# A change to a kernel

A Trainium2 kernel in Tile. Each change is traced through the code before it is run; then its result is given, and at the end why.

## The inputs

From the reference program:

~~~python
D_MODEL = 1024
BATCH = 1
SEQ = 1024
DEPTH = 2
CHUNK = 64
POOL_WINDOWS = (2, 4, 8, 16)
POOL_GROUPS = len(POOL_WINDOWS)
D_POOL = D_MODEL // 2
POOL_GW = D_POOL // POOL_GROUPS
D_CONV = D_MODEL // 2
CONV_WIDTH = 31
D_IN_EVEN = D_POOL + 2 * D_CONV
D_MIX_EVEN = D_POOL + D_CONV
SGU_LEN = 2 * CHUNK
SGU_HEADS = 4
D_SGU = D_MODEL
SGU_HD = D_SGU // SGU_HEADS
D_FF = 2816
FFN_CONV_WIDTH = 3
N_EVEN = (DEPTH + 1) // 2
N_ODD = DEPTH // 2
EPS = 1e-6
kernel_name = "pool_conformer_sgu_convffn_hybrid"
_first_inputs = setup_inputs
~~~

The reference program's inputs, by name, type and shape:

~~~text
x: float32 [1, 1024, 1024]
ev_w_in: float32 [1, 1024, 1536]
ev_pool_w: float32 [1, 4, 128, 128]
ev_pool_scale: float32 [1, 512]
ev_conv_w: float32 [1, 31, 512]
ev_conv_b: float32 [1, 512]
ev_cn_g: float32 [1, 512]
ev_cn_b: float32 [1, 512]
ev_w_out: float32 [1, 1024, 1024]
od_w_in: float32 [1, 1024, 2048]
od_vn_g: float32 [1, 1024]
od_vn_b: float32 [1, 1024]
od_w_s: float32 [1, 4, 128, 128]
od_b_s: float32 [1, 4, 128]
od_w_out: float32 [1, 1024, 1024]
ffn_w_up: float32 [2, 1024, 5632]
ffn_conv_w: float32 [2, 3, 5632]
ffn_conv_b: float32 [2, 5632]
ffn_w_down: float32 [2, 2816, 1024]
mix_norm_g: float32 [2, 1024]
ffn_norm_g: float32 [2, 1024]
final_norm_g: float32 [1024]
~~~

## The kernel

This version passes the check below. Parts that the changes do not touch are left out, as marked.

~~~python
from contextlib import ExitStack, contextmanager, nullcontext
import numpy as np
import concourse.bass as bass
import concourse.tile as tile
from concourse import mybir
from concourse._compat import with_exitstack
from concourse.masks import make_identity
F32 = mybir.dt.float32
F32R = mybir.dt.float32r
BF16 = mybir.dt.bfloat16
AF = mybir.ActivationFunctionType
ALU = mybir.AluOpType
PSUM = bass.MemoryType.PSUM
P = 128
D = 1024
S = 1024
HS = S // 2
KT = D // P
DP = 512
WINDOWS = (2, 4, 8, 16)
CW = 31
DFF = 2816
NF = DFF // P
NB = 2
PAD = 32
NSIDE = (9, 6, 8, 12)
BUFS = {"wr": 2, "wh": 4}
FFN_BUFS = {"hl": 4, "raw": 2, "z": 3}
LEAD = 6
LN0 = (36, 10, 4)
LN1 = (8, 10, 5)
WARM = 9
N0LAG = (20, 33)
NORM_LAG = ((8, 10), (6, 5))
EPS = 1e-6
COLS = {}
_n = 0
for _name, _w in (
    ("mix_g", 2 * KT),
    ("ffn_g", 2 * KT),
    ("fin_g", KT),
# ... lines 42 to 47 left out
    ("vn_b", KT),
    ("fconv_w", 2 * 3 * 2 * NF),
    ("fconv_b", 2 * 2 * NF),
):
    COLS[_name] = _n
    _n += _w
NCOLS = _n
@with_exitstack
def trunk_kernel(ctx: ExitStack, tc: tile.TileContext, a: dict, out: bass.AP):
    nc = tc.nc
    xT, cols_d = a["xT"], a["cols"]
    const = ctx.enter_context(tc.tile_pool(name="const", bufs=1))
    xpool = ctx.enter_context(tc.tile_pool(name="xpool", bufs=1))
    actp = ctx.enter_context(tc.tile_pool(name="actp", bufs=28))
    npool = ctx.enter_context(tc.tile_pool(name="npool", bufs=2))
    tiny = ctx.enter_context(tc.tile_pool(name="tiny", bufs=2))
    weights = {t: ctx.enter_context(tc.tile_pool(name=t, bufs=n)) for t, n in BUFS.items()}
    now = {"turn": {}}
    @contextmanager
    def stage(name, psum):
        with (
            tc.tile_pool(name=name, bufs=1, reuse_waits="tile") as mp,
            tc.tile_pool(name=f"ps_{name}", bufs=psum, space=PSUM, reuse_waits="tile") as pp,
        ):
            now.update(mp=mp, pp=pp)
            yield mp
    def buf(tag, shape, dtype, name):
        return weights[tag].tile(shape, dtype, tag=tag, name=name)
    def ffn_buf(tag, dtype, name, own=None):
        if own is None and tag != "z":
            own = now["turn"][tag] = not now["turn"].get(tag, False)
        if own is False:
            return buf({"raw": "wr", "hl": "wh"}[tag], [P, 2, HS], dtype, name)
        return now["mp"].tile([P, 2, HS], dtype, tag=tag, name=name, bufs=FFN_BUFS[tag])
    def sooner(n):
        return tc.high_priority(offset=n)
    def ps(name):
        return now["pp"].tile([P, HS], F32, tag="pp", name=name)
    def ps2(name):
        return [ps(f"{name}_{h}") for h in range(2)]
    def width(h):
        return HS if h < 2 else HS // 2
    def half(h):
        lo = h * HS if h < 2 else HS + (h - 2) * HS // 2
        return slice(lo, lo + width(h))
    pend = []
    def later(n, fn):
        pend.append([n, fn])
    def tick(n=1):
        for p in pend:
            p[0] -= n
        while True:
            due = [p for p in pend if p[0] <= 0]
            if not due:
                return
            pend.remove(due[0])
            due[0][1]()
    zero = const.tile([P, HS], BF16, name="zero")
    nc.vector.memset(zero, 0.0)
    ident = const.tile([P, P], F32, name="ident")
    make_identity(nc, ident)
    ones = const.tile([P, 1], F32, name="ones")
    nc.vector.memset(ones, 1.0)
    mean_c = const.tile([P, 1], F32, name="mean_c")
    nc.vector.memset(mean_c, 1.0 / DP)
    mhalf = const.tile([P, 4], F32, name="mhalf")
    nc.vector.memset(mhalf, -0.5)
    inv_cnt = const.tile([P, 16], F32, name="inv_cnt")
    for t in range(16):
        nc.gpsimd.memset(inv_cnt[:, t : t + 1], 1.0 / (t + 1))
    table = const.tile([P, 1], F32, name="table")
    nc.scalar.activation(table, ones, AF.Sigmoid)
    g0 = const.tile([P, KT], F32, name="g0")
    nc.scalar.dma_start(g0, cols_d[:, COLS["mix_g"] : COLS["mix_g"] + KT])
    cols = const.tile([P, NCOLS], F32, name="cols")
    def col(name, i):
        c = COLS[name] + i
        return cols[:, c : c + 1]
    def split(src, H, L, leng=None):
        made = nc.scalar.copy(H, src)
        (leng or nc.gpsimd).tensor_tensor(L, src, H.bitcast(F32), op=ALU.subtract)
        return made
    def load_split(src_ap, shape, name, leng=None):
        raw = buf("wr", shape, F32, f"r_{name}")
        nc.sync.dma_start(raw, src_ap)
        H, L = [buf("wh", shape, F32R, f"{i}_{name}") for i in "HL"]
        split(raw, H, L, leng)
        return H, L
    def wtile(w_d, name, leng=None):
        return load_split(w_d, [P, KT, P], name, leng=leng)
    def mm3(outs, wH, wL, xs, first, last):
        for o, (xH, xL) in zip(outs, xs):
            nc.tensor.matmul(o, wH, xH, start=first, stop=False)
            nc.tensor.matmul(o, wH, xL, start=False, stop=False)
        for o, (xH, xL) in zip(outs, xs):
            nc.tensor.matmul(o, wL, xH, start=False, stop=last)
        tick(sum(o.shape[-1] for o in outs) / HS)
    def gemm_half(o, W, act, h, ks=range(KT)):
        for k in ks:
            mm3([o], W[0][:, k], W[1][:, k], [act[k][h]], k == 0, k == KT - 1)
    def gemm(W, act, name):
        pt = ps2(f"p_{name}")
        for k in range(KT):
            mm3(pt, W[0][:, k], W[1][:, k], act[k], k == 0, k == KT - 1)
        return pt
    def gemm_pair(Ws, act, name):
        pts = [[None, None] for _ in range(2)]
        for h in range(2):
            for i in range(2):
                pts[i][h] = ps(f"p_{name}{i}_{h}")
                gemm_half(pts[i][h], Ws[i], act, h)
        return pts
    def token_sums(st, srcs):
        for tb in range(srcs[0].shape[-1] // P):
            for i, s in enumerate(srcs):
                nc.tensor.matmul(
                    st[:, tb : tb + 1],
                    s[:, tb * P : (tb + 1) * P],
                    ones,
                    start=i == 0,
                    stop=i == len(srcs) - 1,
                )
    def rstd(st, n, scale, name):
        v = tiny.tile([P, n], F32, tag="v", name=f"v_{name}")
        nc.vector.tensor_scalar(v, st[:, :n], scale, EPS, op0=ALU.mult, op1=ALU.add)
        r = tiny.tile([P, n], F32, tag="r", name=f"r_{name}")
        nc.gpsimd.tensor_tensor(r, v, mhalf[:, :n], op=ALU.pow)
        return r
    def bcast(r, name):
        st = ps(f"bc_{name}")
        n = r.shape[-1]
        for tb in range(n):
            nc.tensor.matmul(
                st[:, tb * P : (tb + 1) * P],
                r[:, tb : tb + 1].broadcast_to([P, P]),
                ident,
                start=True,
                stop=True,
            )
        return st[:, : n * P]
    x = [xpool.tile([P, S], F32, name=f"x{k}") for k in range(KT)]
    class Norm:
        def __init__(self, gname, goff, name, pool=npool, tags=("acc", "sq")):
            self.g, self.off, self.name, self.pool, self.tags = gname, goff, name, pool, tags
            self.acc = [{} for _ in range(4)]
        def feed(self, k, h, eng=nc.vector):
            n = f"{self.name}{k}{h}"
            acc = self.acc[h]
            sq = self.pool.tile([P, width(h)], F32, tag=self.tags[eng in acc], name=f"sq_{n}", bufs=2)
            nc.scalar.activation(sq, x[k][:, half(h)], AF.Square)
            if eng in acc:
                eng.tensor_tensor(acc[eng], acc[eng], sq, op=ALU.add)
            else:
                acc[eng] = sq
        def apply(self, h, fn, d0, d1):
            n = f"{self.name}{h}"
            def stats():
                st = ps(f"st_{n}")
                token_sums(st, list(self.acc[h].values()))
                with sooner(300):
                    r = rstd(st, width(h) // P, 1.0 / D, n)
                later(d1, lambda: fn(h, bcast(r, n)))
            later(d0, stats)
        def to(self, act, pace):
            def fn(h, rb):
                def one(k):
                    hf = npool.tile([P, HS], F32, tag="hf", name=f"hf_{self.name}{k}{h}", bufs=3)
                    nc.vector.scalar_tensor_tensor(
                        hf, x[k][:, half(h)], col(self.g, self.off + k), rb, op0=ALU.mult, op1=ALU.mult
                    )
                    H, L = act_half(act, k, h)
                    split(hf, H, L, nc.vector if k % 2 == 0 else nc.gpsimd)
                for k in range(KT):
                    later(pace[h] * k, lambda k=k: one(k))
            return fn
    def new_act(n):
        return [[None, None] for _ in range(n)]
    def act_half(act, k, h):
        t = actp.tile([P, 2, HS], F32R, tag="act", name=f"act{k}{h}")
        act[k][h] = [t[:, i] for i in range(2)]
        return act[k][h]
    def out_proj(w_d, act, nxt, fin, name, order=range(KT)):
        for h in range(2):
            for m in range(KT):
                W = wtile(w_d[m], f"{name}{m}_{h}")
                o = ps(f"po_{name}{h}{m}")
                for i, k in enumerate(order):
                    mm3([o], W[0][:, k], W[1][:, k], [act[k][h]], i == 0, i == KT - 1)
                nc.vector.tensor_tensor(x[m][:, half(h)], o, x[m][:, half(h)], op=ALU.add)
                nxt.feed(m, h)
            nxt.apply(h, fin, *NORM_LAG[h])
    def put_set(sets, p, src, leng):
        t = actp.tile([P, 2, HS], F32R, tag="act", name="set")
        nc.scalar.copy(t[:, 0], src)
        leng.tensor_tensor(t[:, 1], src, t[:, 0].bitcast(F32), op=ALU.subtract)
        sets[p].append((t[:, 0], t[:, 1]))
    def new_sets():
        return {p: [] for p in range(1, 8)}
    def hf_tile(name):
        return npool.tile([P, HS], F32, tag="hf", name=name, bufs=3)
    def matmul3(o, H, L, xH, xL, first, last):
        nc.tensor.matmul(o, H, xH, start=first, stop=False, skip_group_check=True)
        nc.tensor.matmul(o, H, xL, start=False, stop=False, skip_group_check=True)
        nc.tensor.matmul(o, L, xH, start=False, stop=last, skip_group_check=True)
    def bank(tag, name):
        return now["pq"].tile([P, HS], F32, tag=tag, name=name)
    class Quad:
        def __init__(self, name, load, sets, evict):
            self.name, self.sets, self.evict = name, sets, evict
            self.load, self.a, self.sums = load, None, None
        def blocks(self, own=None):
            if self.a is None:
                self.a = self.load(own)
            return self.a
        def parts(self, src, name, own=None):
            t = ffn_buf("hl", F32R, f"w{name}_{self.name}", own)
            H, L = [t[:, i].rearrange("p (k c) -> p k c", c=P) for i in range(2)]
            nc.scalar.copy(H, src)
            nc.gpsimd.tensor_tensor(L, src, H.bitcast(F32), op=ALU.subtract)
            return H, L
        def operand(self, p):
            a11, a12, a21, a22 = self.blocks()
            if p == 5:
                s = ffn_buf("hl", F32, f"S_{self.name}")
                self.sums = [s[:, i].rearrange("p (k c) -> p k c", c=P) for i in range(2)]
                s1, s2 = self.sums
                nc.gpsimd.tensor_tensor(s1, a21, a22, op=ALU.add)
                nc.gpsimd.tensor_tensor(s2, s1, a11, op=ALU.subtract)
            if p == 7:
                s3, s4 = self.sums
                nc.gpsimd.tensor_tensor(s3, a11, a21, op=ALU.subtract)
                nc.gpsimd.tensor_tensor(s4, a12, s4, op=ALU.subtract)
            src = {1: a11, 2: a12, 4: a22}[p] if p in (1, 2, 4) else self.sums[{5: 0, 6: 1, 7: 0, 3: 1}[p]]
            return self.parts(src, p)
        def product(self, W, B, o, start):
            for k in range(4):
                matmul3(o, W[0][:, k], W[1][:, k], *B[k], start and k == 0, k == 3)
                tick()
        def copy_on(self, tag, src):
            o = bank(tag, f"{tag}_{self.name}")
            if (tag, now["primed"].get(tag, 0)) in (("qb", 0), ("qb", 1), ("qe", 0), ("qe", 1)):
                now["primed"][tag] = now["primed"].get(tag, 0) + 1
                nc.tensor.matmul(o, zero[:, :P], zero, start=True, stop=True)
            nc.scalar.copy(o, src)
            return o
        def step(self, p):
            W, B = self.operand(p), self.sets[p]
            if p == 1:
                self.qa = bank("qa", f"qa_{self.name}")
                self.product(W, B, self.qa, True)
                self.qb = self.copy_on("qb", self.qa)
            elif p == 5:
                self.qe = bank("qe", f"qe_{self.name}")
                self.product(W, B, self.qe, True)
                self.s5 = hf_tile(f"s5_{self.name}")
                nc.scalar.copy(self.s5, self.qe)
            elif p == 6:
                self.product(W, B, self.qb, False)
                nc.vector.tensor_tensor(self.qe, self.qb, self.s5, op=ALU.add)
            elif p == 2:
                self.product(W, B, self.qa, False)
                self.evict(0, 0, self.qa)
            elif p == 7:
                self.product(W, B, self.qb, False)
                c22 = ps(f"c22_{self.name}")
                nc.vector.tensor_tensor(c22, self.qb, self.s5, op=ALU.add)
                self.evict(1, 1, c22)
            elif p == 3:
                self.product(W, B, self.qe, False)
                self.evict(0, 1, self.qe)
            else:
                self.product(W, B, self.qb, False)
                self.evict(1, 0, self.qb)
        def ready(self, own):
            with sooner(1000 if own else 0):
                a = self.blocks(own)
                self.W = {i: self.parts(a[i], f"e{i}", own) for i in (0, 2, 1, 3)}
        def early(self):
            W, o = self.W, [None, None]
            self.on = [None, None]
            for part in range(2):
                o[part] = bank("qa", f"qa_{self.name}")
                self.product(W[2 * part], self.sets[1], o[part], True)
                with sooner(200):
                    self.on[part] = self.copy_on(("qb", "qe")[part], o[part])
            for part in range(2):
                self.product(W[2 * part + 1], self.sets[2], o[part], False)
                with sooner(200):
                    self.evict(part, 0, o[part])
        def late(self):
            for part in range(2):
                for i, p in enumerate((5, 3)):
                    self.product(self.W[2 * part + i], self.sets[p], self.on[part], False)
                with sooner(200):
                    self.evict(part, 1, self.on[part])
    def run_quads(quads, n_early):
        for i, q in enumerate(quads[:n_early]):
            q.ready(i == 0)
        for q in quads[:n_early]:
            q.early()
        for q in quads[:n_early]:
            q.late()
        n = len(quads)
        order = [(n_early, 1), (n_early, 5)]
        for i in range(n_early, n):
            order += [(i, 6), (i, 2), (i + 1, 1), (i, 7), (i, 3), (i + 1, 5), (i, 4)]
        for i, p in order:
            if i < n:
                quads[i].step(p)
    def first_sets(nxt, sets):
        b0, b1 = [], []
        n = nxt.name
        def minus(eng, o, one, two):
            eng.tensor_tensor(o, one, two, op=ALU.subtract)
        def others(k):
            last = k == 3
            b12, b22 = b1[k][:, 0], b1[k][:, 1]
            t1, b21 = b0[k][:, 0], b0[k][:, 1]
            minus(nc.vector, t1, b22, t1)
            put_set(sets, 6, t1, nc.vector)
            t4 = hf_tile(f"t4_{n}") if last else b21
            minus(nc.gpsimd, t4, b21, t1)
            put_set(sets, 4, t4, nc.gpsimd)
            t3 = hf_tile(f"t3_{n}") if last else b12
            minus(nc.gpsimd, t3, b22, b12)
            put_set(sets, 7, t3, nc.vector)
        def fn(h, rb):
            def norm(k, o):
                nc.vector.scalar_tensor_tensor(
                    o, x[k][:, half(h)], col(nxt.g, nxt.off + k), rb, op0=ALU.mult, op1=ALU.mult
                )
            for k in range(4):
                b = actp.tile([P, 2, HS], F32, tag="act", name=f"b{h}_{n}{k}")
                (b1 if h else b0).append(b)
                for i in range(2):
                    norm(k + 4 * i, b[:, i])
                if h == 0:
                    for i in range(2):
                        put_set(sets, 1 + i, b[:, i], (nc.vector, nc.gpsimd)[i])
                else:
                    put_set(sets, 3, b[:, 1], nc.gpsimd)
                    t1 = b0[k][:, 0]
                    minus(nc.vector, t1, b[:, 0], t1)
                    put_set(sets, 5, t1, nc.vector)
                    later(14 + 6 * k, lambda k=k: others(k))
        return fn
    NP = NF // 2
    EARLY = 2
    def up(layer, sets, hid_d):
        stores = []
        def load(j):
            def fn(own=None):
                raws = []
                for part in range(2):
                    r = ffn_buf("raw", F32, f"r_u{layer}_{part}_{j}", own)
                    r = r.rearrange("p i (k c) -> p (i k) c", c=P)
                    nc.sync.dma_start(r, a["w_up"][layer, part * NF + j])
                    raws.append(r)
                return raws[0][:, :4], raws[0][:, 4:], raws[1][:, :4], raws[1][:, 4:]
            return fn
        def evict(j):
            z, edge, done, kept = [None, None], [None, None], [], []
            def new_z(part):
                if part == 1 and j == EARLY - 1:
                    return [
                        npool.tile([P, HS], F32, tag="sq", name=f"z{part}{h}_{layer}_{j}", bufs=2) for h in range(2)
                    ]
                t = ffn_buf("z", F32, f"z{part}_{layer}_{j}")
                return [t[:, h] for h in range(2)] + [t]
            def fn(part, h, src):
                f = part * NF + j
                w = [col("fconv_w", (layer * 3 + i) * 2 * NF + f) for i in range(3)]
                b = col("fconv_b", layer * 2 * NF + f)
                if z[part] is None:
                    z[part] = new_z(part)
                o = z[part][h]
                nc.scalar.activation(o, src, AF.Identity, bias=b, scale=w[2])
                for s in (1, 2):
                    nc.vector.scalar_tensor_tensor(
                        o[:, s:], src[:, : HS - s], w[2 - s], o[:, s:], op0=ALU.mult, op1=ALU.add
                    )
                done.append((part, h))
                if h == 0:
                    edge[part] = src[:, HS - 2 :]
                    if (part, 1) not in done:
                        if not kept:
                            kept.append(tiny.tile([P, 2, 2], F32, tag="edge", name=f"edge{layer}_{j}", bufs=3))
                        e = kept[0][:, part]
                        nc.scalar.copy(e, edge[part])
                        edge[part] = e
                if (part, 0) in done and (part, 1) in done:
                    o, e = z[part][1], edge[part]
                    for i, c, t in ((0, 1, 1), (0, 0, 0), (1, 1, 0)):
                        oc = o[:, i : i + 1]
                        nc.scalar.activation(oc, e[:, c : c + 1], AF.Identity, bias=oc, scale=w[t])
                if len(done) == 4:
                    for h in range(2):
                        sg = ps(f"sg{layer}_{j}{h}")
                        nc.scalar.activation(sg, z[1][h], AF.Sigmoid)
                        nc.vector.tensor_tensor(sg, z[1][h], sg, op=ALU.mult)
                        nc.vector.tensor_tensor(z[0][h], z[0][h], sg, op=ALU.mult)
                    if j < NF - 2:
                        nc.sync.dma_start(hid_d[j], z[0][2])
                    else:
                        stores.append(lambda: nc.sync.dma_start(hid_d[j], z[0][2]))
            return fn
        run_quads([Quad(f"u{layer}_{j}", load(j), sets, evict(j)) for j in range(NF)], EARLY)
        return stores
    def down(layer, hid_d, nxt, fin, stores):
        A, B = [[None] * 4 for _ in range(2)]
        hid, two_raw, s2 = {}, {}, {}
        s3_d = [tc.dram_tile([P, HS], F32, name=f"s3_{layer}_{i}") for i in range(NP)]
        def hidden(i):
            if i not in hid:
                b = []
                for f in (2 * i, 2 * i + 1):
                    t = actp.tile([P, 2, HS], F32, tag="act", name=f"hid{layer}_{f}")
                    nc.sync.dma_start(t, hid_d[f])
                    b += [t[:, 1], t[:, 0]]
                hid[i] = b
            return hid[i]
        def raw(tag, srcs, name):
            t = ffn_buf(tag, F32, f"d{name}_{layer}")
            for k, src in enumerate(srcs):
                made = nc.sync.dma_start(t[:, k], src)
            return t, made
        def block(r, c, i):
            return a["w_down"][layer, r, c, i]
        def tt(eng, o, one, two, op=ALU.subtract):
            eng.tensor_tensor(o, one, two, op=op)
        def operand_w(p, i):
            if p in (1, 2, 4, 7):
                if i % 2 == 0:
                    ii = range(i, min(i + 2, NP))
                    srcs = [s3_d[k] if p == 7 else block(*{1: (0, 0), 2: (0, 1), 4: (1, 1)}[p], k) for k in ii]
                    two_raw[p], made = raw("raw", srcs, f"{p}_{i}")
                    if stores and i == 2:
                        with tc.issue_after(made.ins):
                            while stores:
                                stores.pop(0)()
                src = two_raw[p][:, i % 2]
            elif p == 5:
                t, _ = raw("raw", [block(1, 0, i), block(1, 1, i)], f"5_{i}")
                src = t[:, 0]
                tt(nc.gpsimd, src, src, t[:, 1], ALU.add)
            elif p == 6:
                t, _ = raw("raw", [block(0, 0, i), block(1, 0, i)], f"6_{i}")
                z, _ = raw("z", [block(1, 1, i), block(0, 1, i)], f"3_{i}")
                s3, src = t[:, 0], t[:, 1]
                tt(nc.gpsimd, s3, s3, src)
                nc.sync.dma_start(s3_d[i], s3)
                tt(nc.vector, src, z[:, 0], s3)
                s2[i] = z[:, 1], src
            else:
                src, s2_i = s2.pop(i)
                tt(nc.gpsimd, src, src, s2_i)
            t = ffn_buf("hl", F32R, f"w{p}_{layer}_{i}")
            nc.scalar.copy(t[:, 0], src)
            tt(nc.gpsimd, t[:, 1], src, t[:, 0].bitcast(F32))
            return t[:, 0], t[:, 1]
        def operand(p, i):
            b11, b12, b21, b22 = hidden(i)
            if p == 5:
                tt(nc.vector, b11, b12, b11)
            elif p == 6:
                tt(nc.vector, b11, b22, b11)
            elif p == 7:
                tt(nc.vector, b12, b22, b12)
            src = {1: b11, 5: b11, 6: b11, 3: b22, 7: b12, 2: b21, 4: b21}[p]
            s = {p: []}
            put_set(s, p, src, nc.vector)
            if p == 2:
                tt(nc.vector, b21, b21, b11)
            return s[p][0]
        def product(q, O, W, X, first, last):
            c = slice(q * P, (q + 1) * P)
            matmul3(O[q], W[0][:, c], W[1][:, c], *X, first, last)
            tick()
        def step(p, i):
            O, first = {1: (A, True), 6: (A, False), 7: (A, False), 5: (B, True), 3: (B, False), 2: (B, True)}[p]
            first = first and i == 0
            W, X = operand_w(p, i), operand(p, i)
            for q in range(4):
                if first:
                    tag = (("qa", "qa", "qb", "qb"), ("qe", "qe", "pp", "pp"))[O is B][q]
                    O[q] = ps(f"p{p}_{layer}_{q}") if tag == "pp" else bank(tag, f"p{p}_{layer}_{q}")
                product(q, O, W, X, first, i == NP - 1)
        def take(O, q, part, h, final=False):
            m = 2 * q + part
            xs = x[m][:, half(h)]
            with sooner(100):
                nc.vector.tensor_tensor(xs, O[q], xs, op=ALU.add)
                if final:
                    nxt.feed(m, h)
        def takes(O, part, h, final=False):
            for q in range(4):
                take(O, q, part, h, final)
        def two(p, r, after_p, after_r):
            for i in range(NP + 2):
                if i < NP:
                    step(p, i)
                    if i == NP - 1:
                        after_p()
                if i >= 2:
                    step(r, i - 2)
            after_r()
        def x12():
            takes(A, 0, 0)
        two(1, 5, lambda: takes(A, 0, 1), lambda: takes(B, 1, 0))
        two(6, 3, x12, lambda: takes(B, 0, 0, True))
        for i in range(NP):
            step(7, i)
        takes(A, 1, 0, True)
        for i in range(NP):
            step(2, i)
        takes(B, 0, 1, True)
        nxt.apply(0, fin, 5, 8)
        tail = NP - 3
        ops = []
        for i in range(NP):
            ops.append((operand_w(4, i), operand(4, i)))
            if i < tail:
                for q in range(4):
                    product(q, A, *ops[i], False, False)
        for q in range(4):
            for i in range(tail, NP):
                product(q, A, *ops[i], False, i == NP - 1)
            take(A, q, 1, 1, True)
        nxt.apply(1, fin, *NORM_LAG[1])
    def ffn(layer, sets, nxt, fin):
        hid_d = [tc.dram_tile([P, 2, HS], F32, name=f"hid{layer}_{j}") for j in range(NF)]
        with (
            tc.tile_pool(name=f"pq{layer}", bufs=2, space=PSUM, reuse_waits="tile") as pq,
            stage(f"ffn{layer}", 2),
        ):
            now.update(pq=pq, primed={})
            stores = up(layer, sets, hid_d)
            down(layer, hid_d, nxt, fin, stores)
            while pend and layer == NB - 1:
                tick()
    with stage("mix0", 8) as mp:
        pw = mp.tile([P, 4, P], F32, name="pw")
        gl = [mp.tile([P, PAD + S], F32, name=f"gl{c}") for c in range(4)]
        for c in range(4):
            nc.gpsimd.memset(gl[c][:, :PAD], 0.0)
        y = [[None, None] for _ in range(4)]
        def conv(c, h, acc):
            def src(k):
                o = PAD + h * HS - (CW - 1 - k)
                return gl[c][:, o : o + HS]
            def w(k):
                return col("conv_w", c * CW + k)
            n = f"{c}{h}"
            nc.scalar.activation(acc, src(CW - 1), AF.Identity, bias=col("conv_b", c), scale=w(CW - 1))
            side = None
            for k in range(NSIDE[c]):
                pr = mp.tile([P, HS], F32, tag="pr" if k else "side", name=f"pr{n}_{k}", bufs=2)
                nc.scalar.activation(pr, src(k), AF.Copy, scale=w(k))
                if side is None:
                    side = pr
                else:
                    nc.gpsimd.tensor_tensor(side, side, pr, op=ALU.add)
            for k in range(CW - 2, NSIDE[c] - 1, -1):
                yield nc.vector.scalar_tensor_tensor(acc, src(k), w(k), acc, op0=ALU.mult, op1=ALU.add)
            if h == 0:
                y[c][0] = mp.tile([P, HS], F32, tag="y", name=f"y{c}0", bufs=4)
            else:
                y[c][1] = gl[c][:, PAD + HS :]
            nc.vector.tensor_tensor(y[c][h], acc, side, op=ALU.add)
        def convs(a_, b_, lead=0):
            runs = [conv(*i, ps("pc%d%d" % i)) for i in (a_, b_)]
            for step in range(lead):
                ins = next(runs[0])
            with tc.issue_after(ins.ins) if lead else nullcontext():
                while runs:
                    runs = [r for r in runs if next(r, None) is not None]
        n0 = [Norm("mix_g", 0, "n0"), Norm("mix_g", 0, "n0", mp, ("side", "pr"))]
        h0 = new_act(KT)
        rb = [mp.tile([P, HS], F32, tag="y", name=f"rb{h}", bufs=4) for h in range(2)]
        warm = ps("warm")
        for i in range(WARM):
            nc.tensor.matmul(warm[:, :P], ident, ident, start=True, stop=True)
        first = []
        for h in range(2):
            src = a["ev_in"][4 + 4 * h]
            raw = buf("wr", [P, KT, P], F32, f"r_first{h}")
            W = [buf("wh", [P, KT, P], F32R, f"{i}_first{h}") for i in "HL"]
            first.append(W)
            step = 4 if h else 2
            for lo in range(0, KT, step):
                ks = slice(lo, lo + step)
                nc.sync.dma_start(raw[:, ks], src[:, ks])
                last_split = split(raw[:, ks], W[0][:, ks], W[1][:, ks], nc.vector)
                if not h:
                    for k in range(lo, lo + step):
                        nc.sync.dma_start(x[k][:, half(0)], xT[k * P : (k + 1) * P, half(0)])
            if h:
                for k in range(KT):
                    nc.sync.dma_start(x[k][:, half(1)], xT[k * P : (k + 1) * P, half(1)])
        nc.scalar.dma_start(cols, cols_d)
        nc.sync.dma_start(pw, a["pool_w"].rearrange("g c d -> c g d"))
        for h in range(2):
            for k in range(KT):
                xk, g = x[k][:, half(h)], g0[:, k : k + 1]
                H, L = act_half(h0, k, h)
                made = nc.scalar.activation(H, xk, AF.Copy, scale=g)
                nc.vector.scalar_tensor_tensor(L, xk, g, H.bitcast(F32), op0=ALU.mult, op1=ALU.subtract)
        p0 = []
        def have_rb(h, p):
            nc.scalar.copy(rb[h], p)
            if h == 1:
                glu(0, *p0)
        for h in range(2):
            with tc.issue_after((made if h else last_split).ins):
                for k in range(KT):
                    n0[h].feed(k, h, nc.gpsimd if k % 2 and not h else nc.vector)
            n0[h].apply(h, have_rb, N0LAG[h], 3)
        def w_in(f):
            return wtile(a["ev_in"][f], f"win{f}")
        def glu(c, pv, pg):
            for h in range(2):
                g = gl[c][:, PAD + h * HS : PAD + (h + 1) * HS]
                nc.vector.tensor_tensor(g, pg[h], rb[h], op=ALU.mult)
                nc.scalar.activation(g, g, AF.Sigmoid)
                (nc.gpsimd if c else nc.vector).tensor_tensor(g, g, rb[h], op=ALU.mult)
                nc.vector.tensor_tensor(g, pv[h], g, op=ALU.mult)
        def val_gate(c):
            pv, pg = [gemm(w_in(f), h0, f"vg{f}") for f in (4 + c, 8 + c)]
            glu(c, pv, pg)
        ya = [None] * 4
        def pool_group(g, delay):
# ... lines 679 to 681 left out
            pa = actp.tile([P, S], F32, tag="act", name=f"pa{g}")
            for h in range(2):
                u = npool.tile([P, n], F32, tag="hf", name=f"u{g}{h}", bufs=3)
# ... lines 685 to 690 left out
                while width < w:
                    t = npool.tile([P, n], F32, tag="acc", name=f"s{g}{h}_{width}")
# ... lines 693 to 701 left out
            def mix():
                pt = ps2(f"ppool{g}")
                for h in range(2):
                    nc.tensor.matmul(pt[h], pw[:, g], pa[:, half(h)], start=True, stop=True)
                H, L = [actp.tile([P, S], F32R, tag="act", name=f"ya{i}{g}") for i in "HL"]
                sc = col("pool_scale", g)
                ya[g] = [(H[:, half(h)], L[:, half(h)]) for h in range(2)]
                for p, (H, L) in zip(pt, ya[g]):
                    nc.scalar.activation(H, p, AF.Copy, scale=sc)
                    nc.vector.scalar_tensor_tensor(L, p, sc, H.bitcast(F32), op0=ALU.mult, op1=ALU.subtract)
            later(delay, mix)
        yb = new_act(4)
        def ln(h, d):
            acc = None
            def center():
# ... lines 717 to 720 left out
                for c in range(4):
                    nc.vector.tensor_tensor(y[c][h], y[c][h], mb, op=ALU.subtract)
                    if c == 0:
                        acc = npool.tile([P, HS], F32, tag="acc", name=f"lacc{h}")
                        nc.scalar.activation(acc, y[c][h], AF.Square)
                    else:
                        sq = npool.tile([P, HS], F32, tag="sq", name=f"lsq{c}{h}", bufs=2)
# ... lines 728 to 730 left out
            def var():
                st = ps(f"st_ln{h}")
                token_sums(st, [acc])
                r = rstd(st, 4, 1.0 / DP, f"ln{h}")
                later(d[2], lambda: swish(r))
            def swish(r):
                rb = bcast(r, f"ln{h}")
                for c in range(4):
                    yt = y[c][h]
                    b = col("cn_b", c)
                    nc.vector.scalar_tensor_tensor(yt, yt, col("cn_g", c), rb, op0=ALU.mult, op1=ALU.mult)
                    sg = npool.tile([P, HS], F32, tag="hf", name=f"ysg{c}{h}", bufs=3)
                    nc.scalar.activation(sg, yt, AF.Sigmoid, bias=b)
                    nc.vector.scalar_tensor_tensor(yt, yt, b, sg, op0=ALU.add, op1=ALU.mult)
                    H, L = act_half(yb, c, h)
                    split(yt, H, L, nc.vector if c % 2 == 0 else nc.gpsimd)
# ... lines 747 to 750 left out
        def wout(m, ks, name):
            src = a["ev_out"][m : m + 2, :, ks].rearrange("m p k c -> p m k c")
            return load_split(src, [P, 2, 4, P], name)
        def out_ya():
            for m in range(KT):
                if m % 2 == 0:
                    W = wout(m, slice(0, 4), f"evoa{m}")
                pt = ps2(f"poa{m}")
                for k in (3, 2, 1, 0):
                    mm3(pt, W[0][:, m % 2, k], W[1][:, m % 2, k], ya[k], k == 3, k == 0)
                for h in range(2):
                    nc.vector.tensor_tensor(x[m][:, half(h)], pt[h], x[m][:, half(h)], op=ALU.add)
        def out_yb(h):
            for m in range(KT):
                if m % 2 == 0:
                    W = wout(m, slice(4, 8), f"evob{m}{h}")
                o = ps(f"pob{m}{h}")
                for k in range(4):
                    mm3([o], W[0][:, m % 2, k], W[1][:, m % 2, k], [yb[k][h]], k == 0, k == 3)
                nc.vector.tensor_tensor(x[m][:, half(h)], o, x[m][:, half(h)], op=ALU.add)
                n1.feed(m, h)
            n1.apply(h, to_h1, *((4, 4), NORM_LAG[1])[h])
# ... lines 773 to 793 left out
    with stage("mix1", 8) as mp:
        bias = mp.tile([P, KT, P], F32, name="bias")
        ws = mp.tile([P, 4, P], F32, name="ws")
# ... lines 797 to 814 left out
        def evict_u(j, pt):
            ut = actp.tile([P, S], F32, tag="act", name=f"ut{j}")
            for h in range(2):
                nc.scalar.activation(ut[:, half(h)], pt[h], AF.Gelu)
            u.append(ut)
# ... lines 820 to 826 left out
        def gate_in(h):
            for ch in range(2):
                pts = [ps(f"pv{h}{ch}_{i}") for i in range(4)]
                for k2 in range(4):
                    src = a["od_in"][k2 * 2 * P : (k2 + 1) * 2 * P, D + ch * HS : D + (ch + 1) * HS]
                    H, L = load_split(src.rearrange("(k p) c -> p k c", p=P), [P, 2, HS], f"wv{h}{ch}{k2}")
# ... lines 833 to 842 left out
                vt = mp.tile([P, 4, HS], F32, tag="v", name=f"v{h}{ch}", bufs=3)
# ... lines 844 to 846 left out
            st = tiny.tile([P, 4, 2, 6], F32, tag="bst", name=f"bst{h}", bufs=1)
            mv = tiny.tile([P, 4, 2], F32, tag="bmv", name=f"bmv{h}", bufs=1)
# ... lines 849 to 852 left out
            ve = tiny.tile([P, 4], F32, tag="v", name=f"ve{h}")
            nc.vector.tensor_scalar(ve, mv[:, :, 1], 1.0, EPS, op0=ALU.mult, op1=ALU.add)
            vr = tiny.tile([P, 4], F32, tag="r", name=f"vr{h}")
# ... lines 856 to 863 left out
        def spatial(h, j):
# ... lines 865 to 874 left out
            H, L = act_half(uv, j, h)
# ... lines 876 to 887 left out
    def final(h, rb):
        def store(k):
            xk = x[k][:, half(h)]
            nc.vector.scalar_tensor_tensor(xk, xk, col("fin_g", k), rb, op0=ALU.mult, op1=ALU.mult)
            nc.sync.dma_start(out[k * P : (k + 1) * P, half(h)], xk)
        for k in range(KT):
            later(0, lambda k=k: store(k))
    ffn(1, h3, n4, final)
def _tiles(w):
    k, f = w.shape
    return np.ascontiguousarray(w.reshape(k // P, P, f // P, P).transpose(2, 1, 0, 3))
def _blocks(w):
    k, m = w.shape
    t = w.reshape(k // P // 2, 2, P, m // P // 2, 2, P).transpose(4, 1, 0, 2, 3, 5)
    return np.ascontiguousarray(t.reshape(2, 2, k // P // 2, P, m // 2))
def _columns(v):
    return np.ascontiguousarray(v).reshape(-1, P).T
def kernel(**inputs):
# ... lines 906 to 939 left out
    aps = {
        k: nc.dram_tensor(f"in_{k}", v.shape, mybir.dt.from_np(v.dtype), kind="ExternalInput").ap()
        for k, v in arrays.items()
    }
    out = nc.dram_tensor("outT", (D, S), F32, kind="ExternalOutput").ap()
# ... lines 945 to 950 left out
~~~

## The check

Each version is built for the chip and then run in the instruction-level simulator with its race detector on. The run must end, and the outputs must be finite and agree with the reference within bounds. A version can fail by a data race, a semaphore race, a deadlock, NaN or inf, wrong values, a read of memory that it has not written, or a refusal by the build. The simulator fills memory that was never written with NaN and refuses most reads of bytes that still belong to an earlier tile. Tile gives a tile its slot at its first write; tiles of one tag take their slots in the order in which the code first writes them, while other ready work may be reordered; a deadlock over slots is found when the kernel is built.

## Change 1, to the kernel above

~~~diff
--- before.py
+++ after.py
@@ -32,6 +32,7 @@
 WARM = 9
 N0LAG = (20, 33)
 NORM_LAG = ((8, 10), (6, 5))
+SUM_STEPS = 22
 EPS = 1e-6
 COLS = {}
 _n = 0
@@ -62,14 +63,14 @@
     npool = ctx.enter_context(tc.tile_pool(name="npool", bufs=2))
     tiny = ctx.enter_context(tc.tile_pool(name="tiny", bufs=2))
     weights = {t: ctx.enter_context(tc.tile_pool(name=t, bufs=n)) for t, n in BUFS.items()}
-    now = {"turn": {}}
+    now = {"turn": {}, "spare": None}
     @contextmanager
     def stage(name, psum):
         with (
             tc.tile_pool(name=name, bufs=1, reuse_waits="tile") as mp,
             tc.tile_pool(name=f"ps_{name}", bufs=psum, space=PSUM, reuse_waits="tile") as pp,
         ):
-            now.update(mp=mp, pp=pp)
+            now.update(mp=mp, pp=pp, spare=None)
             yield mp
     def buf(tag, shape, dtype, name):
         return weights[tag].tile(shape, dtype, tag=tag, name=name)
@@ -82,6 +83,8 @@
     def sooner(n):
         return tc.high_priority(offset=n)
     def ps(name):
+        if now["spare"]:
+            return bank(now["spare"], name)
         return now["pp"].tile([P, HS], F32, tag="pp", name=name)
     def ps2(name):
         return [ps(f"{name}_{h}") for h in range(2)]
@@ -340,13 +343,14 @@
                     self.product(self.W[2 * part + i], self.sets[p], self.on[part], False)
                 with sooner(200):
                     self.evict(part, 1, self.on[part])
-    def run_quads(quads, n_early):
+    def run_quads(quads, n_early, then):
         for i, q in enumerate(quads[:n_early]):
             q.ready(i == 0)
         for q in quads[:n_early]:
             q.early()
         for q in quads[:n_early]:
             q.late()
+        later(SUM_STEPS, then)
         n = len(quads)
         order = [(n_early, 1), (n_early, 5)]
         for i in range(n_early, n):
@@ -393,7 +397,7 @@
         return fn
     NP = NF // 2
     EARLY = 2
-    def up(layer, sets, hid_d):
+    def up(layer, sets, hid_d, sums_d):
         stores = []
         def load(j):
             def fn(own=None):
@@ -446,90 +450,107 @@
                         nc.scalar.activation(sg, z[1][h], AF.Sigmoid)
                         nc.vector.tensor_tensor(sg, z[1][h], sg, op=ALU.mult)
                         nc.vector.tensor_tensor(z[0][h], z[0][h], sg, op=ALU.mult)
+                    def store():
+                        nc.sync.dma_start(hid_d[j // 2][:, j % 2], z[0][2])
                     if j < NF - 2:
-                        nc.sync.dma_start(hid_d[j], z[0][2])
+                        store()
                     else:
-                        stores.append(lambda: nc.sync.dma_start(hid_d[j], z[0][2]))
+                        stores.append(store)
             return fn
-        run_quads([Quad(f"u{layer}_{j}", load(j), sets, evict(j)) for j in range(NF)], EARLY)
+        run_quads(
+            [Quad(f"u{layer}_{j}", load(j), sets, evict(j)) for j in range(NF)],
+            EARLY,
+            lambda: weight_sums(layer, sums_d),
+        )
         return stores
-    def down(layer, hid_d, nxt, fin, stores):
+    CHUNKS = 2 * NP
+    def weight_sums(layer, sums_d):
+        w = a["w_down"][layer]
+        def loads(n):
+            i, cs = n // 2, slice(n % 2 * 2 * P, (n % 2 + 1) * 2 * P)
+            ts = []
+            for c, tag in enumerate(("acc", "sq")):
+                t = npool.tile([P, 2, 2 * P], F32, tag=tag, name=f"ws{c}_{layer}_{n}", bufs=2)
+                nc.sync.dma_start(t, w[:, c, i, :, cs].rearrange("r p c -> p r c"))
+                ts.append(t)
+            def sums():
+                (a11, a21), (a12, a22) = [[t[:, r] for r in range(2)] for t in ts]
+                tt(nc.vector, a22, a21, a22, ALU.add)
+                tt(nc.vector, a21, a11, a21)
+                tt(nc.vector, a11, a22, a11)
+                tt(nc.vector, a12, a12, a11)
+                for t, d in zip(ts, sums_d):
+                    nc.sync.dma_start(d[i // 2][:, :, i % 2, cs], t)
+            return sums
+        def go(n, sums=None):
+            if sums:
+                sums()
+            if n < CHUNKS:
+                made = loads(n)
+                later(SUM_STEPS, lambda: go(n + 1, made))
+        go(0)
+    def tt(eng, o, one, two, op=ALU.subtract):
+        eng.tensor_tensor(o, one, two, op=op)
+    def down(layer, hid_d, sums_d, nxt, fin, stores):
         A, B = [[None] * 4 for _ in range(2)]
-        hid, two_raw, s2 = {}, {}, {}
-        s3_d = [tc.dram_tile([P, HS], F32, name=f"s3_{layer}_{i}") for i in range(NP)]
-        def hidden(i):
-            if i not in hid:
-                b = []
-                for f in (2 * i, 2 * i + 1):
-                    t = actp.tile([P, 2, HS], F32, tag="act", name=f"hid{layer}_{f}")
-                    nc.sync.dma_start(t, hid_d[f])
-                    b += [t[:, 1], t[:, 0]]
-                hid[i] = b
-            return hid[i]
-        def raw(tag, srcs, name):
-            t = ffn_buf(tag, F32, f"d{name}_{layer}")
-            for k, src in enumerate(srcs):
-                made = nc.sync.dma_start(t[:, k], src)
-            return t, made
-        def block(r, c, i):
-            return a["w_down"][layer, r, c, i]
-        def tt(eng, o, one, two, op=ALU.subtract):
-            eng.tensor_tensor(o, one, two, op=op)
+        one, two_, raws = {}, {}, {}
+        n_raw = [0]
+        def hidden(i, h):
+            d = one if h else two_
+            if i not in d:
+                t = actp.tile([P, 2, HS], F32, tag="act", name=f"hid{h}_{layer}_{i}")
+                nc.sync.dma_start(t, hid_d[i][:, :, h])
+                d[i] = [t[:, 0], t[:, 1]]
+            return d[i]
         def operand_w(p, i):
-            if p in (1, 2, 4, 7):
-                if i % 2 == 0:
-                    ii = range(i, min(i + 2, NP))
-                    srcs = [s3_d[k] if p == 7 else block(*{1: (0, 0), 2: (0, 1), 4: (1, 1)}[p], k) for k in ii]
-                    two_raw[p], made = raw("raw", srcs, f"{p}_{i}")
-                    if stores and i == 2:
-                        with tc.issue_after(made.ins):
-                            while stores:
-                                stores.pop(0)()
-                src = two_raw[p][:, i % 2]
-            elif p == 5:
-                t, _ = raw("raw", [block(1, 0, i), block(1, 1, i)], f"5_{i}")
-                src = t[:, 0]
-                tt(nc.gpsimd, src, src, t[:, 1], ALU.add)
-            elif p == 6:
-                t, _ = raw("raw", [block(0, 0, i), block(1, 0, i)], f"6_{i}")
-                z, _ = raw("z", [block(1, 1, i), block(0, 1, i)], f"3_{i}")
-                s3, src = t[:, 0], t[:, 1]
-                tt(nc.gpsimd, s3, s3, src)
-                nc.sync.dma_start(s3_d[i], s3)
-                tt(nc.vector, src, z[:, 0], s3)
-                s2[i] = z[:, 1], src
-            else:
-                src, s2_i = s2.pop(i)
-                tt(nc.gpsimd, src, src, s2_i)
+            if i % 2 == 0:
+                n = min(2, NP - i)
+                own = n_raw[0] % 3 == 0 if n_raw[0] >= 6 else None
+                t = ffn_buf("z" if own else "raw", F32, f"d{p}_{layer}_{i}")
+                n_raw[0] += 1
+                if p in (1, 2, 4):
+                    r, c = {1: (0, 0), 2: (0, 1), 4: (1, 1)}[p]
+                    src = a["w_down"][layer, r, c, i : i + n].rearrange("i p c -> p i c")
+                else:
+                    k, r = {6: (0, 0), 7: (0, 1), 3: (1, 0), 5: (1, 1)}[p]
+                    src = sums_d[k][i // 2][:, r, :n]
+                made = nc.sync.dma_start(t[:, :n], src)
+                if stores and i == 2:
+                    with tc.issue_after(made.ins):
+                        while stores:
+                            stores.pop(0)()
+                raws[p] = t
+            src = raws[p][:, i % 2]
             t = ffn_buf("hl", F32R, f"w{p}_{layer}_{i}")
             nc.scalar.copy(t[:, 0], src)
             tt(nc.gpsimd, t[:, 1], src, t[:, 0].bitcast(F32))
             return t[:, 0], t[:, 1]
         def operand(p, i):
-            b11, b12, b21, b22 = hidden(i)
+            b11, b21 = hidden(i, 1)
+            b12, b22 = hidden(i, 0) if p not in (1, 2) else (None, None)
             if p == 5:
                 tt(nc.vector, b11, b12, b11)
             elif p == 6:
                 tt(nc.vector, b11, b22, b11)
             elif p == 7:
                 tt(nc.vector, b12, b22, b12)
+            elif p == 4:
+                tt(nc.vector, b21, b21, b11)
             src = {1: b11, 5: b11, 6: b11, 3: b22, 7: b12, 2: b21, 4: b21}[p]
             s = {p: []}
             put_set(s, p, src, nc.vector)
-            if p == 2:
-                tt(nc.vector, b21, b21, b11)
             return s[p][0]
         def product(q, O, W, X, first, last):
             c = slice(q * P, (q + 1) * P)
             matmul3(O[q], W[0][:, c], W[1][:, c], *X, first, last)
             tick()
         def step(p, i):
-            O, first = {1: (A, True), 6: (A, False), 7: (A, False), 5: (B, True), 3: (B, False), 2: (B, True)}[p]
+            O, first = {2: (B, True), 1: (A, True), 5: (B, True), 6: (A, False), 3: (B, False), 7: (A, False)}[p]
             first = first and i == 0
             W, X = operand_w(p, i), operand(p, i)
             for q in range(4):
                 if first:
-                    tag = (("qa", "qa", "qb", "qb"), ("qe", "qe", "pp", "pp"))[O is B][q]
+                    tag = (("qb", "qb", "pp", "pp"), ("qe", "qe", "qa", "qa"))[O is B][q]
                     O[q] = ps(f"p{p}_{layer}_{q}") if tag == "pp" else bank(tag, f"p{p}_{layer}_{q}")
                 product(q, O, W, X, first, i == NP - 1)
         def take(O, q, part, h, final=False):
@@ -542,30 +563,27 @@
         def takes(O, part, h, final=False):
             for q in range(4):
                 take(O, q, part, h, final)
-        def two(p, r, after_p, after_r):
-            for i in range(NP + 2):
+        def two(p, r, lag, after_p, after_r):
+            for i in range(NP + lag):
                 if i < NP:
                     step(p, i)
                     if i == NP - 1:
                         after_p()
-                if i >= 2:
-                    step(r, i - 2)
+                if i >= lag:
+                    step(r, i - lag)
             after_r()
-        def x12():
-            takes(A, 0, 0)
-        two(1, 5, lambda: takes(A, 0, 1), lambda: takes(B, 1, 0))
-        two(6, 3, x12, lambda: takes(B, 0, 0, True))
-        for i in range(NP):
-            step(7, i)
-        takes(A, 1, 0, True)
-        for i in range(NP):
-            step(2, i)
-        takes(B, 0, 1, True)
+        two(2, 1, 3, lambda: takes(B, 0, 1), lambda: takes(A, 0, 1))
+        two(5, 6, 2, lambda: takes(B, 1, 0), lambda: takes(A, 0, 0))
+        two(3, 7, 2, lambda: takes(B, 0, 0, True), lambda: takes(A, 1, 0, True))
+        now["spare"] = "qe"
         nxt.apply(0, fin, 5, 8)
         tail = NP - 3
         ops = []
         for i in range(NP):
             ops.append((operand_w(4, i), operand(4, i)))
+            if i == 3:
+                for q in range(4):
+                    nxt.feed(2 * q, 1)
             if i < tail:
                 for q in range(4):
                     product(q, A, *ops[i], False, False)
@@ -575,14 +593,18 @@
             take(A, q, 1, 1, True)
         nxt.apply(1, fin, *NORM_LAG[1])
     def ffn(layer, sets, nxt, fin):
-        hid_d = [tc.dram_tile([P, 2, HS], F32, name=f"hid{layer}_{j}") for j in range(NF)]
+        hid_d = [tc.dram_tile([P, 2, 2, HS], F32, name=f"hid{layer}_{i}") for i in range(NP)]
+        sums_d = [
+            [tc.dram_tile([P, 2, 2, HS], F32, name=f"sums{layer}_{k}_{i}") for i in range((NP + 1) // 2)]
+            for k in range(2)
+        ]
         with (
             tc.tile_pool(name=f"pq{layer}", bufs=2, space=PSUM, reuse_waits="tile") as pq,
             stage(f"ffn{layer}", 2),
         ):
             now.update(pq=pq, primed={})
-            stores = up(layer, sets, hid_d)
-            down(layer, hid_d, nxt, fin, stores)
+            stores = up(layer, sets, hid_d, sums_d)
+            down(layer, hid_d, sums_d, nxt, fin, stores)
             while pend and layer == NB - 1:
                 tick()
     with stage("mix0", 8) as mp:
~~~

### Trace

1. Inventory of the diff, in order.
 - `SUM_STEPS = 22` is a new delay in ticks. `now` gains `"spare"`, reset in `stage`.
 - `ps` goes to `bank(now["spare"], name)` when `spare` is set (PSUM tags of `pq`).
 - `run_quads` takes `then` and schedules it after the early quads.
 - `up`: the store goes to `hid_d[j // 2][:, j % 2]`.
 - `weight_sums`: npool tags `acc`/`sq`, DMA loads of `w_down`, four vector ops, stores to `sums_d`. `tt` moves up one level.
 - `down`: hidden tiles are per half, `operand_w` loads ready sums, `raw` and `z` tags rotate, A holds qb/pp and B holds qe/qa, and the product order is 2,1,5,6,3,7,4.
 - Even-row feeds of half 1 move to p4 `i == 3`; `spare` becomes `"qe"`.
 - `ffn`: `hid_d` is 11 tiles `[P,2,2,HS]`; `sums_d` is 2 × 6 tiles of that shape; `s3_d` goes.

2. Names. `bank`, `tt` and `weight_sums` are closures of `trunk_kernel`, bound before any call reaches them. `ps` tests `now["spare"]`, present from the initial dict.

3. Do the sums finish before they are read? `then` runs 22 ticks after the early quads, and `go(n)` runs at tick 22 + 22n. An entry appended inside `tick` is not decremented until the next call. The last call, `go(22)`, is at tick 506. After the early quads there are 20 quads × 7 steps × 4 ticks = 560. So all 22 chunks are traced in `up`, and `sums_d` reads come later in code. Tile derives the write-to-read dependency on those dram tiles.

4. Chunk shapes. `n` gives `i = n // 2` and a column half of 256. `w[:, c, i, :, cs]` is [2, P, 256], rearranged to [P, 2, 256], matching `t`. The store goes to `d[i // 2][:, :, i % 2, cs]`, [P, 2, 256]. First chunk: i=0, columns 0–255. Middle, n=11: i=5, tile 2, slot 1, columns 256–511. Last, n=21: i=10, tile 5, slot 0. Slot 1 of tile 5 is never written; is it read? For i=10, `n = min(2, NP - i)` = 1, so only `:1` is read.

5. Values of the sums. Formerly p5 used a21+a22, p7 used a11−a21, p6 used a22−(a11−a21), p3 used a12 minus p6's. Now a22←a21+a22; a21←a11−a21; a11←a22−a11 = a21+a22−a11; a12←a12−a11. Tile 0 holds (p6, p7), tile 1 holds (p3, p5). The map `{6: (0, 0), 7: (0, 1), 3: (1, 0), 5: (1, 1)}` agrees.

6. Hidden operands. Formerly b11, b12, b21, b22 were f0h1, f0h0, f1h1, f1h0. Now `hidden(i, 1)` gives f0h1, f1h1 and `hidden(i, 0)` gives f0h0, f1h0, matching the store `[:, j % 2]` of a [P, 2, HS] tile. In-place updates: p2 reads b21 while original; p1 reads b11 while original; p5 makes b12−b11; p6 b22−b11; p3 reads b22; p7 makes b22−b12; p4 subtracts p6's b11 from b21. In `two(5, 6, 2, ...)`, step 6 of i trails step 5 of i by two trips, and step 5 never touches another i. The results equal the old ones.

7. Accumulators. P2 goes from B to (0,1), P1 from A to (0,1), P5 from B to (1,0), P1+P6 from A to (0,0), P5+P3 from B to (0,0), P1+P6+P7 from A to (1,0), plus P4 to (1,1). These are the former contributions. `takes(A, 0, 0)` is in `after_r` of 5/6, before step 7 writes A. B's p5 gets new banks at i=0, after `takes(B, 0, 1)`. A's starts occur once, at p1. As the Trainium skill's PSUM page states, a start clears written-bits over the whole bank; each `O[q]` has its own bank, so no group clears another.

8. Can the banks deadlock? Tags qa, qb and qe have two each, plus two pp: 8. B takes qe,qe,qa,qa; A takes qb,qb,pp,pp and keeps pp until the end. A `ps` call on `pp` while A holds both slots would wait for ever if A's remaining products sat behind it. Between p1 and the `spare` line the pending list holds no Norm stats of `nxt`, and `weight_sums` uses no PSUM. After that line, st and bc go to `qe`, whose B tiles had their last read in `takes(B, 0, 0, True)`. In layer 1 the final `while pend` loop still has `spare` set: st and bc of each half follow one another through two slots. `stage` clears `spare` for mix1 and the next ffn.

9. Does a broadcast live past its pool? With `nxt.apply(0, fin, 5, 8)`, the broadcast is traced at tick 13 of p4's 44, as formerly. `fin`'s pace for layer 0 is in lines not printed. The tile now lies in `pq`, which has the same `reuse_waits="tile"` and closes after the stage pool, so the visible lines give it no shorter life.

10. Raw tiles. `raws[p]` lives for two steps, and at most two products are interleaved, so two raw tiles are live, counting the new one. `raw` alternates two pools of two slots; `z` has three and is used from count 6 on. Deferred stores hold z tiles until p2, i=2 (count 1), so `z` is not asked for first. The load named by `issue_after(made.ins)` needs a slot freed by earlier quads, not by the stores. `hidden(10, 1)` is traced at p2, i=10, after both stores.

11. `act` slots: up to 22 hidden tiles, leaving 6 of 28. p4 holds three operand tiles for the tail (i=8,9,10), which fits; three `hl` pairs fit in 4+4.

12. `acc`/`sq`: two slots each, and [P,2,256] F32 is 2 KiB, as [P,HS]. The z tiles of quad 1 in `sq` finish in the late part, before `go(0)`. Each chunk's old tiles are summed and stored in code before the next load. Norm feeds use these tags only in `down`. Half 1's even feeds at i=3 read x rows whose (0,1) sums ended in the first pair; the odd rows are fed after their last add. All eight rows are fed once per half.

13. Legality. The new vector ops have SBUF operands on the same partitions; new DMAs touch only DRAM and SBUF. `take` reads one PSUM input. SBUF gains no new tag.

14. Forecast: the riskiest new access is the Norm's PSUM use while A keeps both pp banks. `now["spare"] = "qe"`, placed after B's last take, closes it. No fault is found on the printed lines; the remaining doubt is scheduler pressure over slots. A pass is expected.

Verdict before the run: it passes the check (chance of passing: 84 in 100).

### Result

The version passed the check.

## Why change 1 passed

A near version deadlocked:

~~~text
DeadlockException: Deadlock detected!
Tile r_odu1_7737 (needed by I-7738, InstDMACopy from kernel.py::133) is waiting for a slot of tag 'wr' of pool 'wr' (bufs=2); all of that tag's slots are held by d4_0_10_7659, r_odu0_7731.
Tile w4_0_9_7652 (needed by I-7653, InstTensorCopy from kernel.py::523) is waiting for a slot of tag 'wh' of pool 'wh' (bufs=4); all of that tag's slots are held by w4_0_1_7439, w4_0_3_7488, w4_0_5_7564, w4_0_7_7624.
Tile st_n20_7449 (needed by I-7450, InstMatmult from kernel.py::164) is waiting for a slot of tag 'pp' of pool 'ps_ffn0' (bufs=2); all of that tag's slots are held by p1_0_2_6126, p1_0_3_6130.
[cut]
~~~

From that version to this one:

~~~diff
--- before.py
+++ after.py
@@ -64,5 +64,5 @@
     tiny = ctx.enter_context(tc.tile_pool(name="tiny", bufs=2))
     weights = {t: ctx.enter_context(tc.tile_pool(name=t, bufs=n)) for t, n in BUFS.items()}
-    now = {"turn": {}}
+    now = {"turn": {}, "spare": None}
     @contextmanager
     def stage(name, psum):
@@ -71,5 +71,5 @@
             tc.tile_pool(name=f"ps_{name}", bufs=psum, space=PSUM, reuse_waits="tile") as pp,
         ):
-            now.update(mp=mp, pp=pp)
+            now.update(mp=mp, pp=pp, spare=None)
             yield mp
     def buf(tag, shape, dtype, name):
@@ -84,4 +84,6 @@
         return tc.high_priority(offset=n)
     def ps(name):
+        if now["spare"]:
+            return bank(now["spare"], name)
         return now["pp"].tile([P, HS], F32, tag="pp", name=name)
     def ps2(name):
@@ -574,4 +576,5 @@
         two(5, 6, 2, lambda: takes(B, 1, 0), lambda: takes(A, 0, 0))
         two(3, 7, 2, lambda: takes(B, 0, 0, True), lambda: takes(A, 1, 0, True))
+        now["spare"] = "qe"
         nxt.apply(0, fin, 5, 8)
         tail = NP - 3
~~~

The change leaves two of A's banks on tag `pp` (`("qb", "qb", "pp", "pp")`) from product 1 until the last `take(A, q, 1, 1, True)`. That pool has two slots, so a `pp` request made during product 4 has to wait for one of A's last takes, and cannot be met if A's remaining products sit behind it. `nxt.apply(0, fin, 5, 8)` makes one: `stats` runs on the fifth tick, after the product i=1, q=0.

In the near version `ps` could only use `pp`. Its message says `st_n20_7449` waits for `pp`, held by `p1_0_2_6126` and `p1_0_3_6130`, which are A's q=2 and q=3. `w4_0_1_7439`, whose products q=1 to 3 follow the statistics in code order, holds a `wh` slot, and `w4_0_9_7652` waits for that tag. Likely the product-4 matmuls sat behind the statistics matmul, and A's banks are freed only after those products. The message is cut, so this last link is an inference.

Here `now["spare"] = "qe"` stands before `nxt.apply`, and `ps` then returns `bank(now["spare"], name)`. The `qe` slots held B's q=0 and 1, last read in `takes(B, 0, 0, True)`. `stage` sets `spare=None` again. Before the change, A took `qa` and `qb`, and B's `pp` banks had been read by `takes(B, 0, 1, True)` before `nxt.apply`. The rule, that a slot waits for its holder's last access, comes from the code and the message.

On a chip. No chip run of this version is shown, and a pass in the simulator leaves that open.

The trace in hindsight. The forecast was right. Step 8 decided it: A keeps both `pp` slots, so the statistics cannot use `pp` and here go to `qe`; the near version's message shows exactly that wait.

Step 12 is false in "Norm feeds use these tags only in `down`": `n0[0]` uses the default tags `acc` and `sq` of `npool` in mix0, and `out_proj` also calls `nxt.feed`. None of the printed feeds is traced while the chunks of `weight_sums` run, which is inside `up`, so the conclusion stands.

The other counts hold: last `go` at tick 506 of 560, 22 chunks, 28 − 22 = 6 `act` slots, tick 13 of 44. Step 9 rested partly on left-out lines for layer 0's `fin`. The pass settles, for the build and simulator, the doubt over slot pressure in step 14.

To carry over. When a change makes an accumulator hold every slot of a PSUM tag for longer, list each request for that tag traced between the accumulator's first write and its last read, deferred callbacks included, and check that none with the accumulator's remaining work behind it still waits for that tag; sending it to a tag whose holders are already finished is one cure.
